# A change to a kernel

A Trainium2 kernel in Tile. Each change is traced through the code before it is run; then its result is given, and at the end why.

## The inputs

From the reference program:

~~~python
D_MODEL = 1024
BATCH = 1
SEQ = 2048
DEPTH = 1
DEC_BATCH = 8
DEC_SEQ = 4
PAST_LEN = 16384
PAGE_SIZE = 128
N_BRANCH = 4
BRANCH_W = D_MODEL // 2
CONV_W = 4
EPS = 1e-6
SSD_HEADDIM = 64
SSD_HEADS = BRANCH_W // SSD_HEADDIM
SSD_GROUPS = 2
SSD_RPG = SSD_HEADS // SSD_GROUPS
SSD_STATE = 64
SSD_CONV_CH = BRANCH_W + 2 * SSD_GROUPS * SSD_STATE
SSD_CHUNK = 128
S5_GROUP = 16
S5_GROUPS = BRANCH_W // S5_GROUP
S5_STATE = 64
ML_HEADS = 4
ML_HEADDIM = BRANCH_W // ML_HEADS
ML_CHUNK = 128
HG_HEADS = 4
HG_HEADDIM = BRANCH_W // HG_HEADS
HG_CHUNK = 64
IN_SPLITS = (BRANCH_W, SSD_CONV_CH, SSD_HEADS,
             BRANCH_W, BRANCH_W,
             BRANCH_W, BRANCH_W, BRANCH_W, ML_HEADS, ML_HEADS,
             BRANCH_W, BRANCH_W, BRANCH_W, BRANCH_W,
             N_BRANCH * D_MODEL)
D_IN = sum(IN_SPLITS)
kernel_name = "hybrid_ssd_s5_mlstm_hgrn2_decode_step"
F32 = jnp.float32
_first_inputs = setup_inputs
_narrow_inputs = setup_inputs
~~~

## The kernel

This version passes the check below. Parts that the changes do not touch are left out, as marked.

~~~python
import math
from contextlib import ExitStack
import numpy as np
import concourse.bass as bass
import concourse.tile as tile
from concourse import mybir
F = mybir.dt.float32
FR = mybir.dt.float32r
BF = mybir.dt.bfloat16
I32 = mybir.dt.int32
AF = mybir.ActivationFunctionType
OP = mybir.AluOpType
AX = mybir.AxisListType
PSUM = bass.MemoryType.PSUM
P = 128
NTOK = 2048
NS = 32
NB = 4
TB = 512
TX = TB + NS
RW = 3 + TB + 56
EPS = 1e-6
KT = 8
WIDX = dict(xbc=0, u=6, gate=10, cx=14, cz=18, co=22, df=26, di=30, dq=34, dg=38, merge=42)
CV = dict(nw=0, scw=8, scb=32, mcw=38, mcb=54, snw=58, mnw=62, msk=66, hnw=70, hlb=74)
NCV = 78
RVD = dict(b=0, alog=16, D=24)
NRV = 32
CO = dict(ident=0, tri=136, lvl=264, tris=648, ustrs=680, mbt=712, msb=968, mrow=976)
NCO = 984
class K:
    def __init__(self, tc, ctx, ins, outs, nblocks=NB, parts="ABCD"):
        self.tc, self.nc, self.ctx = tc, tc.nc, ctx
        self.i, self.o = ins, outs
        self.nblocks = nblocks
        self.parts = parts
        self.wcount = 0
    def pool(self, name, bufs, **kw):
        return self.ctx.enter_context(self.tc.tile_pool(name=name, bufs=bufs, **kw))
    def setup(self):
# ... lines 41 to 53 left out
        self.cst = cp.tile([P, NCO], F, name="cst")
        self.cv = cp.tile([P, NCV], F, name="cv")
        self.rv = cp.tile([P, NRV], F, name="rv")
        self.dq = getattr(nc, DQ)
        c = self.cst
        self.ident = c[:, 0:128]
# ... lines 60 to 66 left out
        self.ones = cp.tile([P, P], F, name="ones")
        nc.vector.memset(self.ones, 1.0)
    def late_consts(self):
        nc = self.nc
        nc.sync.dma_start(self.cst[:, 136:], self.i["cst"][:, 136:])
        nc.sync.dma_start(self.cv, self.i["cvec"])
        nc.sync.dma_start(self.rv, self.i["rvec"].partition_broadcast(P))
    def cvec(self, name, j, n=1):
        o = CV[name] + j
        return self.cv[:, o:o + n]
    def rsqrt(self, v, tag, m=P):
        nc = self.nc
        y = self.sp.tile([P, 5], F, tag=tag + "_y", name=tag + "_y", bufs=2)[:m, :v.shape[1]]
        t = self.sp.tile([P, 5], F, tag=tag + "_t", name=tag + "_t", bufs=2)[:m, :v.shape[1]]
        v = v[:m]
        nc.vector.tensor_scalar(t.bitcast(I32), v.bitcast(I32), 1, None, op0=OP.logical_shift_right)
        nc.vector.tensor_scalar(y.bitcast(I32), t.bitcast(I32), -1, 0x5F3759DF, op0=OP.mult, op1=OP.add)
        for _ in range(3):
            nc.vector.tensor_tensor(t, y, y, op=OP.mult)
            nc.vector.scalar_tensor_tensor(t, t, -0.5, v, op0=OP.mult, op1=OP.mult)
            nc.vector.scalar_tensor_tensor(y, t, 1.5, y, op0=OP.add, op1=OP.mult)
        return y
    def role(self, tag, name):
        return self.mp.tile([P, 645], F, tag="r" + tag, name=name, bufs=ROLES[tag])
    def psum(self, shape, name, dense=False):
        pool = self.pp if dense else self.pm
        t = pool.tile([P, 512], F, tag="pj" if dense else "mx", name=name)
        return t
    def wtile(self, src, width=1024):
# ... lines 96 to 98 left out
        raw = self.wp.tile([P, WW], F, tag="wraw", name=f"wraw{n}", bufs=WRB)[:, :width]
        nc.sync.dma_start(raw, src)
        hi = self.wp.tile([P, WW], FR, tag="whi", name=f"whi{n}", bufs=WHB)[:, :width]
        nc.scalar.copy(hi, raw)
        lo = self.wp.tile([P, WW], FR, tag="wlo", name=f"wlo{n}", bufs=WHB)[:, :width]
# ... lines 104 to 108 left out
    def slices(self, nb):
        return [(0, 272), (272, 272)] if nb == 0 else [(0, 512)]
    def chunks(self, nb):
        r = [(c, c * 128, 128) for c in range(4)]
        return r + [(4, 512, NS)] if nb == 0 else r
    def proj_cm(self, nb, widx, evac, name):
        nc = self.nc
        hi, lo = self.wtile(self.i["win"][widx])
        hi = hi.rearrange("p (k m) -> p k m", k=KT)
        lo = lo.rearrange("p (k m) -> p k m", k=KT)
        for (o, n) in self.slices(nb):
            ps = self.psum(None, f"pj_{name}_{nb}_{o}", True)[:, :n]
            for k in range(KT):
                nc.tensor.matmul(ps, hi[:, k], self.xhi[k][:, o:o + n], start=(k == 0), stop=False)
                nc.tensor.matmul(ps, hi[:, k], self.xlo[k][:, o:o + n], start=False, stop=False)
                nc.tensor.matmul(ps, lo[:, k], self.xhi[k][:, o:o + n], start=False, stop=(k == KT - 1))
            evac(ps, o, n)
    def proj_tm(self, nb, src, evac, name, width=256):
        nc = self.nc
        w = []
        for half in range(2):
            hi, lo = self.wtile(src[half], 4 * width)
            w.append((hi.rearrange("p (k m) -> p k m", k=4), lo.rearrange("p (k m) -> p k m", k=4)))
        for (c, o, m), ps in self.token_major(nb, w, self.xhi, self.xlo, f"pt_{name}_{nb}", width):
            evac(ps, c, m)
# ... lines 134 to 147 left out
    def x_stats(self, nb):
        nc = self.nc
        ss = self.sp.tile([P, 5], F, tag="xss", name=f"xss{nb}", bufs=2)
        for c in range(4):
            xt = self.tm.tile([P, 1280], F, tag="tm", name=f"xt{nb}_{c}", bufs=TMB)[:, :1024]
            nc.sync.dma_start(xt, self.i["x"][nb * TB + c * P:nb * TB + (c + 1) * P, :])
            nc.scalar.activation(xt, xt, AF.Square, accum_out=ss[:, c:c + 1])
        v = self.sp.tile([P, 5], F, tag="xv", name=f"xv{nb}", bufs=2)
        nc.vector.tensor_scalar(v[:, :4], ss[:, :4], 1.0 / 1024, EPS, op0=OP.mult, op1=OP.add)
        self.xrs = self.rsqrt(v[:, :4], "xr")
    def first_x(self):
# ... lines 159 to 161 left out
        for (c, o, m) in self.chunks(0):
            if c < 4:
                xt = self.tm.tile([P, 1280], F, tag="tm", name=f"xt0_{c}", bufs=TMB)[:, :1024]
            else:
                xt = self.wp.tile([P, WW], FR, tag="wlo", name="xt0_s", bufs=WHB).bitcast(F)[:, :1024]
# ... lines 167 to 170 left out
        new = lambda n: [self.xp.tile([P, TX], FR, tag=f"{n}{k}", name=f"{n}0_{k}") for k in range(KT)]
        self.xhi, self.xlo = new("xhi"), new("xlo")
        for (c, o, m) in self.chunks(0):
            xt = xts[c][:m]
            ss = self.sp.tile([P, 5], F, tag="xss", name=f"xss0_{c}", bufs=2)
            junk = self.wp.tile([P, WW], FR, tag="whi", name=f"xsq0_{c}", bufs=WHB).bitcast(F)[:m, :1024]
            nc.scalar.activation(junk, xt, AF.Square, accum_out=ss[:m, 0:1])
            v = self.sp.tile([P, 5], F, tag="xv", name=f"xv0_{c}", bufs=2)
# ... lines 179 to 191 left out
    def load_x(self, nb):
        nc = self.nc
        rs = self.xrs
        rb = self.cm.tile([P, TX], F, tag="cm", name=f"rb{nb}", bufs=CMB)
# ... lines 196 to 201 left out
        for k in range(KT):
            xr = self.cm.tile([P, TX], F, tag="t2", name=f"xr{nb}_{k}", bufs=T2B)[:, :TB]
            nc.sync.dma_start(xr, self.i["xT"][:, k, (nb - 1) * TB:nb * TB])
            hi = self.xp.tile([P, TX], FR, tag=f"xhi{k}", name=f"xhi{nb}_{k}")
            lo = self.xp.tile([P, TX], FR, tag=f"xlo{k}", name=f"xlo{nb}_{k}")
# ... lines 207 to 212 left out
    def small_gates(self, nb):
        nc = self.nc
        ncc = 5 if nb == 0 else 4
        G = self.G
        gt = self.cm.tile([P, TX], F, tag="t2", name=f"gt{nb}", bufs=T2B)
# ... lines 218 to 230 left out
        self.dt = self.sp.tile([P, 5, 8], F, tag="dt", name=f"dt{nb}", bufs=2)
# ... lines 232 to 237 left out
    def merge(self, nb, i, m, o, n, w, th):
        nc = self.nc
        gh, gl = w
        pg = self.psum(None, f"pg_{nb}_{i}_{m}_{o}", True)[:, :n]
        for k in range(KT):
            nc.tensor.matmul(pg, gh[:, k], self.xhi[k][:, o:o + n], start=(k == 0), stop=False)
            nc.tensor.matmul(pg, gh[:, k], self.xlo[k][:, o:o + n], start=False, stop=False)
            nc.tensor.matmul(pg, gl[:, k], self.xhi[k][:, o:o + n], start=False, stop=(k == KT - 1))
        nc.scalar.activation(th, pg, AF.Tanh, scale=0.5)
    def merge_w(self, i, m):
        gh, gl = self.wtile(self.i["win"][WIDX["merge"] + i * 8 + m])
        return gh.rearrange("p (k m) -> p k m", k=KT), gl.rearrange("p (k m) -> p k m", k=KT)
    def merge_first(self, nb, i):
        self.acc = []
        for m in range(8):
            self.acc.append(self.xp.tile([P, TX], F, tag=f"acc{m}", name=f"acc{nb}_{m}"))
            w = self.merge_w(i, m)
            for (o, n) in self.slices(nb):
                self.merge(nb, i, m, o, n, w, self.acc[m][:, o:o + n])
            yield
    def gates(self, nb, i, first, last):
        nc = self.nc
        if last:
            self.mhi = [self.cm.tile([P, TX], F, tag="cm", name=f"mhi{nb}_{m}", bufs=CMB).bitcast(FR) for m in range(8)]
# ... lines 262 to 264 left out
        for m in range(8):
# ... lines 266 to 271 left out
            for (o, n) in self.slices(nb):
                a = self.acc[m][:, o:o + n]
                if not first:
                    th = self.cm.tile([P, TX], F, tag="t2", name=f"gth_{nb}_{i}_{m}_{o}", bufs=T2B)[:, :n]
# ... lines 276 to 293 left out
    def out(self, nb):
# ... lines 295 to 297 left out
        ss = self.sp.tile([P, 4, 5], F, tag="oss", name=f"oss{nb}", bufs=1)
# ... lines 299 to 303 left out
        for nq in range(4):
            r = self.tm.tile([P, 5, 256], F, tag="tm", name=f"res{nb}_{nq}", bufs=TMB)
            cs = slice(nq * 256, (nq + 1) * 256)
            if end and nq % 2 == 0:
                fnw = self.cm.tile([P, TX], F, tag="cm", name=f"fnw{nb}_{nq}", bufs=CMB)[:, :512]
# ... lines 309 to 317 left out
            for (c, o, m), ps in self.token_major(nb, w, self.mhi, self.mlo, f"po_{nb}_{nq}", 256, ks):
                nc.vector.tensor_tensor(r[:m, c], r[:m, c], ps, op=OP.add)
                junk = self.sp.tile([P, 256], BF, tag="osq", name=f"osq{nb}_{nq}_{c}", bufs=1)[:m]
# ... lines 321 to 330 left out
        v = self.sp.tile([P, 5], F, tag="ov", name=f"ov{nb}", bufs=1)
        v2 = self.sp.tile([P, 5], F, tag="ov2", name=f"ov2{nb}", bufs=1)
# ... lines 333 to 337 left out
        fnw = self.wp.tile([P, WW], F, tag="wraw", name=f"fnw{nb}", bufs=WRB)[:, :1024]
# ... lines 339 to 347 left out
    def out_end(self, nb, nq, c, m, ss, res, fw):
# ... lines 349 to 354 left out
        elif nq == 3 and c in (1, 3, 4):
            lo = c - 1 if c < 4 else 4
            v = self.sp.tile([P, 5], F, tag="ov", name=f"ov{nb}_{c}", bufs=1)[:, :c + 1 - lo]
# ... lines 358 to 373 left out
    def new_y(self, nb, i, j):
        hi = self.yp.tile([P, TX], FR, tag="yh", name=f"yh{nb}_{i}_{j}", bufs=YB)
        lo = self.yp.tile([P, TX], FR, tag="yl", name=f"yl{nb}_{i}_{j}", bufs=YB)
        self.y.setdefault(i, ([], []))
        self.y[i][0].append(hi)
        self.y[i][1].append(lo)
        return hi, lo
    def conv_tile(self, nb, widx, halo, hin, hout, w, b, name, dst=None):
        nc = self.nc
        raw = self.cm.tile([P, RW], F, tag="raw", name=f"raw_{name}_{nb}", bufs=2)
# ... lines 384 to 389 left out
        def evac(ps, o, n):
            n1 = min(n, TB - o)
            nc.scalar.copy(raw[:, 3 + o:3 + o + n1], ps[:, :n1])
            if n1 < n:
                nc.scalar.copy(rs[:, :, 3:7], ps[:, n1:n].rearrange("p (b t) -> p b t", b=8))
        self.proj_cm(nb, widx, evac, name)
        nc.gpsimd.tensor_copy(halo, raw[:, TB:TB + 3])
        acc = self.cm.tile([P, TX], F, tag="cm", name=f"cv_{name}_{nb}", bufs=CMB)
# ... lines 398 to 405 left out
        T = TX if nb == 0 else TB
        th = self.cm.tile([P, TX], F, tag="t2", name=f"th_{name}_{nb}", bufs=T2B)
# ... lines 408 to 413 left out
    def ssd_setup(self):
        nc, cp = self.nc, self.cp
        self.ssd_halo = cp.tile([P, 6, 3], F, name="ssd_halo")
        self.ssd_hin = cp.tile([P, 6, 8, 3], F, name="ssd_hin")
        nc.sync.dma_start(self.ssd_hin, self.i["ssd_conv"])
        self.ssd_hout = self.ssd_hin
        self.ssd_h = cp.tile([P, 256], F, name="ssd_h")
        nc.vector.memset(self.ssd_h, 0.0)
        self.negA = cp.tile([P, 8], F, name="negA")
        nc.scalar.activation(self.negA, self.rv[:, 16:24], AF.Exp)
        nc.vector.tensor_scalar(self.negA, self.negA, -1.0, None, op0=OP.mult)
        self.Dh = cp.tile([P, 8], F, name="Dh")
        nc.vector.tensor_scalar(self.Dh, self.rv[:, 24:32], 0.5, None, op0=OP.mult)
    def ssd_inproj(self, nb):
        nc = self.nc
        self.xbc = []
        T = TX if nb == 0 else TB
        for j in range(6):
            dst = None
            if j == 5:
                self.CTm = [self.cm.tile([P, TX], F, tag="cm", name=f"CT{nb}_{g}", bufs=CMB) for g in range(2)]
# ... lines 435 to 442 left out
    def ssd_z(self, nb):
        nc = self.nc
        self.zs = []
        self.G = G = self.sp.tile([P, 5, 16], F, tag="G", name=f"G{nb}", bufs=2)
        if nb == 0:
            nc.vector.memset(G, 0.0)
        for q in range(2):
            zt = self.tm.tile([P, 5, 256], F, tag="tm", name=f"zs{nb}_{q}", bufs=TMB)
            def evac(ps, c, m, zt=zt, b=slice(8 * q, 8 * q + 8)):
                nc.scalar.activation(zt[:m, c], ps[:, :256], AF.Tanh, scale=0.5)
                nc.vector.scalar_tensor_tensor(zt[:m, c], zt[:m, c], 1.0, ps[:, :256], op0=OP.add, op1=OP.mult)
                nc.vector.tensor_tensor(G[:m, c, b], ps[:, 256:264], self.rv[:m, b], op=OP.add)
# ... lines 455 to 459 left out
    def ssd_core(self, nb, c, m):
# ... lines 461 to 465 left out
        D = [self.cm.tile([P, TX], F, tag="cm", name=f"D{nm}_{g}", bufs=CMB)[:m, :4 * m] for g in range(2)]
# ... lines 467 to 474 left out
        BT, CT = self.xbc[4][:, o:o + m], [t[:, o:o + m] for t in self.CTm]
# ... lines 476 to 478 left out
        Bt = self.mp.tile([P, P], F, tag="ssdB", name=f"Bt{nm}", bufs=2)[:m]
# ... lines 480 to 495 left out
    def ssd_intra(self, nb, c, m, D, xdt):
        nc = self.nc
        yi = self.psum(None, f"yi{nb}_{c}")[:m]
        for h in range(8):
            hs = slice(h * 64, (h + 1) * 64)
            nc.tensor.matmul(yi[:, hs], D[h // 4][:, h % 4], xdt[:, hs], start=True, stop=True)
        return yi
# ... lines 503 to 516 left out
    def ssd_y(self, nb, c, m, yi, yo, xs):
# ... lines 518 to 528 left out
        v = self.sp.tile([P, 5], F, tag="yv", name=f"yv{nm}", bufs=2)
# ... lines 530 to 534 left out
    def ssd_mix(self, nb):
        nc = self.nc
        ncc = 5 if nb == 0 else 4
        self.a_all = self.sp.tile([P, 5, 8], F, tag="a_all", name=f"a_all{nb}", bufs=1)
        self.dtq = self.sp.tile([P, 5, 8], F, tag="dtq", name=f"dtq{nb}", bufs=1)
# ... lines 540 to 543 left out
        self.ea = self.sp.tile([P, 5, 8], F, tag="ea", name=f"ea{nb}", bufs=1)
        self.nac = self.sp.tile([P, 5, 8], F, tag="nac", name=f"nac{nb}", bufs=1)
        dec = self.sp.tile([P, 4, 4], F, tag="dec", name=f"dec{nb}", bufs=1)
        self.arow = [self.dp.tile([32, P], F, tag="arow", name=f"arow{nb}", bufs=2)]
        rows = self.cm.tile([P, TX], F, tag="t2", name=f"ssdr{nb}", bufs=T2B)
# ... lines 549 to 559 left out
        self.dte = self.sp.tile([P, 5, 8], F, tag="dte", name=f"dte{nb}", bufs=1)
# ... lines 561 to 563 left out
        if nb == 0:
            self.arow.append(self.dp.tile([8, NS], F, name="arows"))
            nc.tensor.matmul(pe[:NS, 64:72], self.tris, self.a_all[:NS, 4], start=True, stop=True)
            nc.scalar.activation(self.ea[:NS, 4], pe[:NS, 64:72], AF.Exp)
            nc.vector.tensor_scalar(self.nac[:NS, 4], pe[:NS, 64:72], -1.0, None, op0=OP.mult)
            nc.tensor.transpose(pe[:8, 256:256 + NS], self.nac[:NS, 4], self.ident[:NS, :NS])
            nc.scalar.mul(rows[:8, P:P + NS], pe[:8, 256:256 + NS], -1.0)
            self.dq.dma_start(self.arow[1], rows[:8, P:P + NS])
        self.yss = self.sp.tile([P, 2, 5], F, tag="yss", name=f"yss{nb}", bufs=1)
# ... lines 573 to 583 left out
        for j in range(4):
# ... lines 585 to 587 left out
            for c in range(4):
                nc.tensor.transpose(pt[:, c * P:(c + 1) * P], yt[:, c], self.ident)
            self.split(hi[:, :TB], lo[:, :TB], pt, self.cvec("snw", j))
            if nb == 0:
                pt = self.psum(None, f"ypts{nb}_{j}")
                nc.tensor.transpose(pt[:, :NS], yt[:NS, 4], self.ident[:NS, :NS])
                self.split(hi[:, TB:], lo[:, TB:], pt[:, :NS], self.cvec("snw", j))
    def finish(self, nb, i):
        T = TX if nb == 0 else TB
        ts, scale = self.yt[i]
        for j, t in enumerate(ts):
            hi, lo = self.new_y(nb, i, j)
            self.split(hi[:, :T], lo[:, :T], t[:, :T], scale)
    def split(self, hi, lo, src, scale):
        nc = self.nc
        nc.scalar.mul(hi, src, scale)
        nc.vector.scalar_tensor_tensor(lo, src, scale, hi.bitcast(F), op0=OP.mult, op1=OP.subtract)
    def ssd_sample(self, nb):
        nc = self.nc
        a = self.a_all[:NS, 4]
        hh = [self.yp.tile([P, TX], F, tag="yh" if u < 2 else "yl", name=f"ssd_h0{u}", bufs=YB)[:, :512]
# ... lines 609 to 612 left out
        tmp = self.cm.tile([P, TX], F, tag="t2", name="ssd_tmp", bufs=T2B)
# ... lines 614 to 622 left out
        for g in range(2):
            gs = slice(g * 64, (g + 1) * 64)
            nc.scalar.activation(dec[gs], pe[gs, 64:128].rearrange("p (b h) -> p b h", b=8)[:, :, 4 * g:4 * g + 4], AF.Exp)
        D, xdt, xs, xde, Bt, CT = self.ssd_core(nb, 4, NS)
# ... lines 627 to 631 left out
        for u in range(2):
            Bm.append(self.role("f", f"Bm{u}")[:NS, :512].rearrange("p (h t) -> p h t", h=4))
            nc.vector.tensor_tensor(Bm[u], Bt.unsqueeze(1).to_broadcast([NS, 4, P]),
                                    self.msb[:, 4 * u:4 * u + 4].unsqueeze(2).to_broadcast([NS, 4, P]), op=OP.mult)
        yo = self.psum(None, "yos")[:NS]
        for g in range(2):
            gs = slice(g * 64, (g + 1) * 64)
            cs = slice(g * 256, (g + 1) * 256)
            for b in range(8):
                nc.tensor.matmul(yo[:, cs], Cm[:, g, b], hh[b // 2][:, b % 2], start=(b == 0), stop=(b == 7))
# ... lines 642 to 645 left out
        for b2 in range(4):
            st = self.psum(None, f"sts{b2}").rearrange("p (b n) -> p b n", b=2)
            for b in range(2):
                for g in range(2):
                    gs = slice(g * 64, (g + 1) * 64)
                    nc.tensor.matmul(st[gs, b], Bm[b2 // 2][:, (b2 % 2) * 2 + b, gs], xde[:, g * 256:(g + 1) * 256],
                                     start=True, stop=True)
# ... lines 653 to 656 left out
    def ssd_final(self):
        nc = self.nc
        h = self.role("b", "ssdhf")[:, :256]
        nc.vector.tensor_scalar(h, self.ssd_h, 2.0, None, op0=OP.mult)
        nc.sync.dma_start(self.o["p_ssd"], h)
        nc.sync.dma_start(self.o["p_ssd_conv"], self.ssd_halo)
    def hg_setup(self):
        nc, cp = self.nc, self.cp
        self.S = [cp.tile([P, P], F, name=f"hgS{h}") for h in range(4)]
# ... lines 666 to 668 left out
        e = cp.tile([P, 4], F, name="hg_e")
        r = cp.tile([P, 4], F, name="hg_r")
# ... lines 671 to 675 left out
        self.hgc = cp.tile([P, 4, 4], F, name="hgc")
# ... lines 677 to 679 left out
        nc.vector.tensor_scalar(self.hgc[:, 3], self.hgc[:, 1], -1.0, 1.0, op0=OP.mult, op1=OP.add)
    def lvl(self, l):
        o = CO["lvl"] + (l + 1) * 64
        return self.cst[:, o:o + 64].bitcast(I32)
    def silu2(self, nb, widx, name):
        nc = self.nc
        t = self.cm.tile([P, TX], F, tag="cm", name=f"{name}_{nb}", bufs=CMB)
        def evac(ps, o, n):
            nc.scalar.activation(t[:, o:o + n], ps, AF.Tanh, scale=0.5)
            nc.vector.scalar_tensor_tensor(t[:, o:o + n], t[:, o:o + n], 1.0, ps, op0=OP.add, op1=OP.mult)
        self.proj_cm(nb, widx, evac, name)
        return t
    def tm_copy(self, nb, widx, name):
        t = self.tm.tile([P, 5, 256], F, tag="tm", name=f"{name}_{nb}", bufs=TMB)
        self.proj_tm(nb, self.i["win"][widx:widx + 2], lambda ps, c, m: self.nc.scalar.copy(t[:m, c], ps), name)
        return t
    def hg_head(self, nb, h):
        nc = self.nc
        if h % 2 == 0:
# ... lines 699 to 701 left out
        T = TX if nb == 0 else TB
        nm = f"{nb}_{h}"
        f = self.cm.tile([P, TX], F, tag="cm", name=f"hf{nm}", bufs=CMB)
        k0 = self.cm.tile([P, TX], F, tag="cm", name=f"hk0{nm}", bufs=CMB)
        def evac(ps, o, n):
            th = self.cm.tile([P, TX], F, tag="t2", name=f"hth{nm}_{o}", bufs=T2B)[:, :n]
            nc.scalar.activation(th, ps, AF.Tanh, scale=0.5)
            c = lambda i: self.hgc[:, i, h:h + 1]
            nc.vector.tensor_scalar(f[:, o:o + n], th, c(0), c(1), op0=OP.mult, op1=OP.add)
            nc.vector.tensor_scalar(k0[:, o:o + n], th, c(2), c(3), op0=OP.mult, op1=OP.add)
        self.proj_cm(nb, WIDX["df"] + h, evac, f"hf{h}")
        yield
        q = self.silu2(nb, WIDX["dq"] + h, f"hq{h}")
        qC = self.cm.tile([P, TX], F, tag="cm", name=f"hqc{nm}", bufs=CMB)
        nc.vector.tensor_tensor(qC[:, :T], q[:, :T], f[:, :T], op=OP.mult)
        X1 = self.role(HXR, f"hx{nm}")
        kR = self.cm.tile([P, TX], F, tag="cm", name=f"hk{nm}", bufs=CMB)
        x1, q4, qC4 = [t[:, :T].rearrange("p (b u) -> p b u", u=4) for t in (X1, q, qC)]
        nc.gpsimd.tensor_copy(x1[:, :, 0:2], q4[:, :, 1::2])
        nc.scalar.copy(q[:, 1:T:2], qC[:, 1:T:2])
        nc.vector.tensor_tensor(qC[:, 1:T:2], qC[:, 1:T:2], f[:, 0:T:2], op=OP.mult)
        nc.scalar.copy(x1[:, :, 2:4], qC4[:, :, 2:4])
        nc.gpsimd.tensor_tensor(kR[:, 0:T:2], k0[:, 0:T:2], f[:, 1:T:2], op=OP.mult)
        nc.scalar.copy(kR[:, 1:T:2], k0[:, 1:T:2])
        Cn = self.role("c", f"hC{nm}")
        nc.vector.tensor_tensor(Cn[:, :T // 2], f[:, 0:T:2], f[:, 1:T:2], op=OP.mult)
# ... lines 728 to 730 left out
        yield
        c4 = lambda t: t[:, :512].rearrange("p (c t) -> p c t", c=4)
        att = c4(self.role("a", f"hatt{nm}"))
        atts = None
        if nb == 0:
            atts = self.sp.tile([NS, NS], F, tag="atts", name=f"hatts{h}", bufs=2)
        pa = self.psum(None, f"hpa{nm}_d")
        for c in range(4):
            cs = slice(c * P, (c + 1) * P)
            nc.tensor.matmul(pa[:, cs], k0[:, cs], q[:, cs], start=True, stop=True)
        mk = self.cst[:, CO["lvl"]:CO["lvl"] + P]
        nc.vector.tensor_tensor(att, c4(pa), mk.unsqueeze(1).to_broadcast([P, 4, P]), op=OP.mult)
        if nb == 0:
            pa = self.psum(None, f"hpa{nm}_ds")
            nc.tensor.matmul(pa[:NS, :NS], k0[:, TB:TX], q[:, TB:TX], start=True, stop=True)
            nc.vector.tensor_tensor(atts, pa[:NS, :NS], mk[:NS, :NS], op=OP.mult)
        for l in range(1, 7):
            m = 1 << l
            pa = self.psum(None, f"hpa{nm}_{l}")
            if l == 1:
                for c in range(4):
                    cs = slice(c * P, (c + 1) * P)
                    nc.tensor.matmul(pa[:, cs], kR[:, cs], X1[:, cs], start=True, stop=True)
                todo = [(att, pa, P)]
                if nb == 0:
                    ps = self.psum(None, f"hpa{nm}_s")
                    nc.tensor.matmul(ps[:NS, :NS], kR[:, TB:TX], X1[:, TB:TX], start=True, stop=True)
                    todo.append((atts, ps[:NS, :NS], NS))
                for (at, ps, w) in todo:
                    av, pv = at, ps
                    if w == P:
                        av, pv = at.rearrange("p c t -> p (c t)"), ps
                    n4 = (4 if w == P else 1, w // 4)
                    sp4 = lambda t: t.rearrange("p (c b u) -> p c b u", c=n4[0], u=4)
                    av, pv = sp4(av), sp4(pv)
                    mkd = self.ident[:w, :w].bitcast(I32).rearrange("p (b u) -> p b u", u=4)[:, :, 1::2]
                    mku = self.lvl(1)[:w, :w // 2].rearrange("p (b u) -> p b u", u=2)
                    bc = lambda t: t.unsqueeze(1).to_broadcast([w, n4[0], n4[1], 2])
                    nc.vector.copy_predicated(av[:, :, :, 1::2], bc(mkd), pv[:, :, :, 0:2])
                    nc.vector.copy_predicated(av[:, :, :, 2:4], bc(mku), pv[:, :, :, 2:4])
            elif m <= 16:
                b = 64 // m
                up = lambda t, n: t.rearrange("p (b u m) -> p b u m", u=2, m=m)[:, :n, 1]
                pv = pa[:, 0:256].rearrange("p (c b m) -> p c b m", c=4, m=m)
                for c in range(4):
                    o = c * P
                    nc.tensor.matmul(pv[:, c], kR[:, o:o + P], up(qC[:, o:o + P], b), start=True, stop=True)
                mk = self.lvl(l)
                av = att.rearrange("p c (b u m) -> p c b u m", u=2, m=m)[:, :, :, 1]
                nc.vector.copy_predicated(av, mk.rearrange("p (b m) -> p b m", m=m).unsqueeze(1)
                                          .to_broadcast([P, 4, b, m]), pv)
            else:
                pa = pa.rearrange("p (c t) -> p c t", c=4)
                for c in range(4):
                    o = c * P
                    for u in ((0, 64) if m == 32 else (0,)):
                        nc.tensor.matmul(pa[u:u + m, c, u + m:u + 2 * m], kR[:, o + u:o + u + m],
                                         qC[:, o + u + m:o + u + 2 * m], start=True, stop=True)
                for u in ((0, 64) if m == 32 else (0,)):
                    nc.scalar.copy(att[u:u + m, :, u + m:u + 2 * m], pa[u:u + m, :, u + m:u + 2 * m])
            if m > 2:
                n = TB // m if m > 4 else n
            nn = T if m <= 2 else TB
            b = nn // (2 * m)
            qv = qC[:, :nn].rearrange("p (b u m) -> p b u m", u=2, m=m)
            kv = kR[:, :nn].rearrange("p (b u m) -> p b u m", u=2, m=m)
            Cv = C[:, co:co + 2 * b].rearrange("p (b u) -> p b u", u=2)
            nc.vector.tensor_tensor(qv[:, :, 1], qv[:, :, 1], Cv[:, :, 0:1].to_broadcast([P, b, m]), op=OP.mult)
# ... lines 799 to 806 left out
        for c in range(4):
            nc.tensor.transpose(pk[:, c], kR[:, c * P:(c + 1) * P], self.ident)
        krt = c4(self.role("b", f"hkrt{nm}"))
        nc.scalar.copy(krt, pk)
        pd = self.psum(None, f"hpd{nm}").rearrange("p (c t) -> p c t", c=4)
        po = self.psum(None, f"hpo{nm}").rearrange("p (c t) -> p c t", c=4)
        S = self.S[h]
        for c in range(4):
            nc.tensor.matmul(pd[:, c], krt[:, c], v[:, c], start=True, stop=True)
        for c in range(4):
            nc.tensor.matmul(po[:, c], att[:, c], v[:, c], start=True, stop=False)
            nc.tensor.matmul(po[:, c], qC[:, c * P:(c + 1) * P], S, start=False, stop=True)
            nc.vector.scalar_tensor_tensor(S, S, C[:, co + c:co + c + 1], pd[:, c], op0=OP.mult, op1=OP.add)
        ncc = 5 if nb == 0 else 4
        on = self.role("e", f"hon{nm}").rearrange("p (c t) -> p c t", c=5)[:, :, 0:P]
        ss = self.sp.tile([P, 5], F, tag="hss", name=f"hss{nm}", bufs=2)
        if nb == 0:
            nc.vector.memset(ss, 1.0)
            pos = self.hg_sample(nb, h, v, atts, kR, qC, Cn[:, co4:co4 + T // 4][:, P:])
            nc.scalar.activation(on[:NS, 4], pos, AF.Square, accum_out=ss[:NS, 4:5])
        for c in range(4):
            nc.scalar.activation(on[:, c], po[:, c], AF.Square, accum_out=ss[:, c:c + 1])
        yield
        vv = self.sp.tile([P, 5], F, tag="hvv", name=f"hvv{nm}", bufs=2)
# ... lines 831 to 834 left out
        for c in range(4):
            nc.tensor.transpose(pt[:, c * P:(c + 1) * P], on[:, c], self.ident)
        nw = self.cvec("hnw", h)
        nc.vector.scalar_tensor_tensor(gs[:, :TB], pt, nw, gs[:, :TB], op0=OP.mult, op1=OP.mult)
        if nb == 0:
            nc.scalar.mul(on[:NS, 4], pos, rs[:NS, 4:5])
            pt = self.psum(None, f"hpts{nm}")
            nc.tensor.transpose(pt[:, :NS], on[:NS, 4], self.ident[:NS, :NS])
            nc.vector.scalar_tensor_tensor(gs[:, TB:TX], pt[:, :NS], nw, gs[:, TB:TX], op0=OP.mult, op1=OP.mult)
        self.yt.setdefault(3, ([], 0.5))[0].append(gs)
    def hg_sample(self, nb, h, v, atts, kR, qC, C4):
        nc = self.nc
        S0 = self.tm.tile([P, 1280], F, tag="tm", name=f"hS0{h}", bufs=TMB)[:, :1024].rearrange("p (b v) -> p b v", b=8)
        nc.sync.dma_start(S0, self.i["hgrn"][:, h])
        qk = self.role("d", f"hqm{h}")
        qm = qk[:, :256].rearrange("p (b t) -> p b t", b=8)
        nc.vector.tensor_tensor(qm, qC[:, TB:TX].unsqueeze(1).to_broadcast([P, 8, NS]), self.mbt, op=OP.mult)
        pos = self.psum(None, f"hpos{h}")[:NS, :P]
        nc.tensor.matmul(pos, atts, v[:NS, 4], start=True, stop=False)
        for b in range(8):
            nc.tensor.matmul(pos, qm[:, b], S0[:, b], start=False, stop=(b == 7))
        pk = self.psum(None, f"hpks{h}")[:NS, :P]
        nc.tensor.transpose(pk, kR[:, TB:TX], self.ident)
        kt = qk[:NS, 256:256 + P]
        nc.scalar.copy(kt, pk)
        nc.vector.tensor_tensor(S0, S0, C4.unsqueeze(2).to_broadcast([P, 8, P]), op=OP.mult)
        for u in range(2):
            pd = self.psum(None, f"hpds{h}_{u}").rearrange("p (b v) -> p b v", b=4)
            us = slice(4 * u, 4 * u + 4)
            vm = self.role("f", f"hvm{h}_{u}")[:NS, :512].rearrange("p (b t) -> p b t", b=4)
            nc.vector.tensor_tensor(vm, v[:NS, 4].unsqueeze(1).to_broadcast([NS, 4, P]),
                                    self.msb[:, us].unsqueeze(2).to_broadcast([NS, 4, P]), op=OP.mult)
            nc.tensor.matmul(pd, kt, vm, start=True, stop=True)
            nc.vector.tensor_tensor(S0[:, us], S0[:, us], pd, op=OP.add)
        nc.sync.dma_start(self.o["s_hgrn"][:, h], S0)
        return pos
    def hg_final(self):
        for h in range(4):
            self.nc.sync.dma_start(self.o["p_hgrn"][:, h], self.S[h])
    def ml_setup(self):
        nc, cp = self.nc, self.cp
        self.ml_halo = cp.tile([P, 4, 3], F, name="ml_halo")
        self.ml_hin = cp.tile([P, 4, 8, 3], F, name="ml_hin")
        nc.sync.dma_start(self.ml_hin, self.i["ml_conv"])
        self.ml_hout = self.ml_hin
        self.C = [cp.tile([P, 129], F, name=f"mlC{h}") for h in range(4)]
        for h in range(4):
            nc.gpsimd.memset(self.C[h], 0.0)
        self.mcar = cp.tile([4, 1], F, name="mcar")
        nc.vector.memset(self.mcar, 0.0)
        self.m0 = cp.tile([4, 8], F, name="m0")
        nc.sync.dma_start(self.m0, self.i["ml_m"])
        self.n0 = cp.tile([P, 4, 8], F, name="n0")
        nc.sync.dma_start(self.n0, self.i["ml_n"])
        ng = cp.tile([P, P + NS], F, name="neg")
        nc.sync.dma_start(ng, self.i["neg"])
        self.neg, self.negs = ng[:, :P], ng[:NS, P:]
        self.mlM = [self.dp.tile([P, P], F, name=f"mlM{h}") for h in range(4)]
        for h in range(4):
            wt = self.cm.tile([P, TX], F, tag="t2", name=f"mlwt{h}", bufs=T2B)[:, :2 * P]
# ... lines 895 to 897 left out
            m = self.cm.tile([P, TX], F, tag="t2", name=f"mlMs{h}", bufs=T2B)[:, :P]
            nc.scalar.copy(m, pm)
            nc.sync.dma_start(self.mlM[h], m)
        self.skh = cp.tile([P, 4], F, name="skh")
        nc.vector.tensor_scalar(self.skh, self.cv[:, CV["msk"]:CV["msk"] + 4], 0.5, None, op0=OP.mult)
    def ml_rows(self, nb):
        nc = self.nc
        T = TX if nb == 0 else TB
        row = lambda n: self.cm.tile([P, TX], F, tag="cm", name=f"{n}{nb}", bufs=CMB)
# ... lines 907 to 948 left out
        self.mlrd = self.dp.tile([4, TX], F, tag="mlrd", name=f"mlrd{nb}", bufs=2)
        self.dq.dma_start(self.mlrd[:, :T], r[:, :T])
        ncc = 5 if nb == 0 else 4
        self.mlc = self.sp.tile([P, 5, 3, 4], F, tag="mlc", name=f"mlc{nb}", bufs=2)
# ... lines 953 to 963 left out
        self.mcs = self.sp.tile([P, 48], F, tag="mcs", name=f"mcs{nb}", bufs=2)
# ... lines 965 to 969 left out
    def ml_head(self, nb, h):
        nc = self.nc
        T = TX if nb == 0 else TB
        if h % 2 == 0:
            self.so = self.tm.tile([P, 5, 256], F, tag="tm", name=f"so{h}_{nb}", bufs=TMB)
            def evac(ps, c, m, so=self.so):
                nc.scalar.activation(so[:m, c], ps, AF.Tanh, scale=0.5)
# ... lines 977 to 981 left out
        KS = 0.5 * P ** -0.5
        w = self.mp.tile([P, 3, P], F, tag="mlw", name=f"mlw{nm}", bufs=2)
# ... lines 984 to 991 left out
        q = self.cm.tile([P, TX], F, tag="cm", name=f"mq{nm}", bufs=CMB)
# ... lines 993 to 996 left out
        c4 = lambda t: t[:, :512].rearrange("p (c t) -> p c t", c=4)
        nc.gpsimd.memset(va[:, :, 128:129], 1.0)
        pv = self.psum(None, f"mpv{nm}").rearrange("p (c t) -> p c t", c=4)
# ... lines 1000 to 1008 left out
        W = c4(Wr)
        self.dq.dma_start(Wr[:, :512], self.mlrd[h, :TB].partition_broadcast(P))
        nc.gpsimd.tensor_tensor(W, W, self.neg.unsqueeze(1).to_broadcast([P, 4, P]), op=OP.add)
# ... lines 1012 to 1022 left out
        C = self.C[h]
# ... lines 1024 to 1042 left out
        d = self.sp.tile([P, 5], F, tag="mld", name=f"mld{nm}", bufs=2)
        st = self.sp.tile([P, 5, 6], F, tag="mlst", name=f"mlst{nm}", bufs=2)
        ag = self.sp.tile([P, 5, 2], F, tag="mlag", name=f"mlag{nm}", bufs=2)
# ... lines 1046 to 1059 left out
        vv = self.sp.tile([P, 5], F, tag="mlvv", name=f"mlvv{nm}", bufs=2)
# ... lines 1061 to 1076 left out
    def ml_sample(self, h, w, xc, xs, nd, KS):
        nc = self.nc
        ss = slice(TB, TX)
        C0 = self.tm.tile([P, 1280], F, tag="tm", name=f"mC0{h}", bufs=TMB)[:, :1032].rearrange("p (b v) -> p b v", b=8)
        nc.sync.dma_start(C0[:, :, 0:128], self.i["ml_C"][:, h])
        nc.gpsimd.tensor_copy(C0[:, :, 128], self.n0[:, h])
        qk = self.sp.tile([P, 2, NS], F, tag="mqks", name=f"mqks{h}", bufs=1)
# ... lines 1084 to 1090 left out
        pv = self.psum(None, f"mpvs{h}")[:NS]
        xm = self.sp.tile([P, NS], F, tag="mxs", name=f"mxs{h}", bufs=1)
# ... lines 1093 to 1096 left out
        W = self.sp.tile([NS, NS], F, tag="mWs", name=f"mWs{h}", bufs=1)
# ... lines 1098 to 1100 left out
        we = self.sp.tile([NS, 1], F, tag="mwe", name=f"mwe{h}", bufs=1)
# ... lines 1102 to 1109 left out
        nc.vector.tensor_tensor(qm, q.unsqueeze(1).to_broadcast([P, 8, NS]), self.mbt, op=OP.mult)
# ... lines 1111 to 1117 left out
        cs = self.mcs[:, 16 + h * 8:24 + h * 8]
        nc.vector.tensor_tensor(C0, C0, cs.unsqueeze(2).to_broadcast([P, 8, 129]), op=OP.mult)
# ... lines 1120 to 1132 left out
    def ml_final(self):
        nc = self.nc
        for h in range(4):
            wk = self.mp.tile([P, 3, P], F, tag="mlw", name=f"mlwf{h}", bufs=2)[:, 0]
            nc.sync.dma_start(wk, self.i["mlw"][h, :, 1])
            pc = self.psum(None, f"mlCf{h}")[:, :129]
            nc.tensor.matmul(pc, wk, self.C[h], start=True, stop=True)
            nc.scalar.mul(self.C[h], pc, 0.5 * P ** -0.5)
            nc.sync.dma_start(self.o["p_ml_Cn"][:, h], self.C[h])
        nc.sync.dma_start(self.o["p_ml_m"], self.mcar)
        nc.sync.dma_start(self.o["p_ml_conv"], self.ml_halo)
# ... lines 1144 to 1196 left out
        tt(cs, b, cq, op=OP.mult)
        tt(u, a, sq, op=OP.mult)
        tt(cs, cs, u, op=OP.subtract)
# ... lines 1200 to 1213 left out
    def s5_setup(self):
# ... lines 1215 to 1217 left out
        self.dT = [dp.tile([P, 1024], F, name=f"dT{q}") for q in range(4)]
        self.dLB = [dp.tile([P, 1024], F, name=f"dLB{q}") for q in range(4)]
        self.dLC = [dp.tile([P, 1024], F, name=f"dLC{q}") for q in range(4)]
        self.dTab = [dp.tile([P, 1024], F, name=f"dTab{q}") for q in range(4)]
        scr, Bc, Cc, Db = [self.xp.tile([P, TX], F, tag=f"acc{4 + u}", name=f"s5c{u}") for u in range(4)]
        tile = lambda n: self.cm.tile([P, TX], F, tag="cm", name=n, bufs=CMB)
        self.s5t = tile("s5t1"), tile("s5t2")
        self.nscr = 0
        def take():
            self.nscr += 1
            return scr[:, self.nscr * 16 - 16:self.nscr * 16]
# ... lines 1229 to 1238 left out
        sn, cs = t16("sn"), t16("cs")
        self.sincos(th, sn, cs)
        ar, ai = t16("ar"), t16("ai")
        tt(ar, mag, cs, op=OP.mult)
# ... lines 1243 to 1260 left out
        up = [pw[:, 128 * v:128 * v + 128].rearrange("p (g j) -> p g j", j=8) for v in range(2)]
# ... lines 1262 to 1270 left out
        self.a4 = cp.tile([P, 2, 32], F, name="s5a4")
# ... lines 1272 to 1275 left out
        av = self.a4.rearrange("p v (g w) -> p v g w", w=2)
# ... lines 1277 to 1280 left out
        self.Hc = cp.tile([P, 32], F, name="s5Hc")
# ... lines 1282 to 1293 left out
        self.r8 = cp.tile([P, 32], F, name="s5r8")
# ... lines 1295 to 1334 left out
        for q in range(4):
# ... lines 1336 to 1341 left out
            XB = [gcj(big("s5Xr")), gcj(big("s5Xi"))]
# ... lines 1343 to 1345 left out
            for h in range(2):
                LB = big(f"s5LB{h}_")
# ... lines 1348 to 1364 left out
            T = self.tm.tile([P, 1280], F, tag="tm", name=f"s5Tm{q}", bufs=TMB)[:, :1024]
# ... lines 1366 to 1376 left out
            LC = [gcj(big("s5Lr")), gcj(big("s5Li"))]
# ... lines 1378 to 1384 left out
    def s5_inproj(self, nb):
        nc = self.nc
        dram = lambda n, q, k: self.dp.tile([8, P, k], F, tag=f"s5{n}{q}", name=f"s5{n}{nb}_{q}", bufs=2)
# ... lines 1388 to 1393 left out
        for q in range(4):
            ut = self.cm.tile([P, TX], F, tag="cm", name=f"s5u{nb}_{q}", bufs=CMB)
            if nb == 0:
                us = self.cm.tile([P, TX], F, tag="t2", name=f"s5us{q}", bufs=T2B)[:, :128]
                nc.gpsimd.memset(us, 0.0)
            def evac(ps, o, n):
                n1 = min(n, TB - o)
                uv = ut[:, :TB].rearrange("p (j k) -> p j k", j=8)[:, :, o // 8:(o + n1) // 8]
                nc.scalar.copy(uv, ps[:, :n1].rearrange("p (k j) -> p j k", j=8))
                if n1 < n:
                    for v in range(2):
                        nc.scalar.copy(us[:, 96 * v:96 * v + 32].rearrange("p (j b) -> p j b", j=4),
                                       ps[:, n1:n].rearrange("p (b j) -> p j b", j=4))
# ... lines 1407 to 1412 left out
    def s5_quarter(self, nb, q):
# ... lines 1414 to 1420 left out
        U = self.role("a", f"s5U{nm}")[:, :640].rearrange("p (g k) -> p g k", g=8)
# ... lines 1422 to 1425 left out
        big = lambda nme: self.tm.tile([P, 1280], F, tag="tm", name=f"{nme}{nm}", bufs=TMB)[:, :1024]
        LB = big("s5b")
        self.dq.dma_start(LB, self.dLB[q])
        LB = LB.rearrange("p (g m) -> p g m", g=8)
# ... lines 1430 to 1432 left out
        E = []
# ... lines 1434 to 1455 left out
        inj = self.sp.tile([P, 8], F, tag="s5inj", name=f"s5inj{nm}", bufs=2)
# ... lines 1457 to 1461 left out
        H = self.role("f", f"s5H{nm}")[:, :584].rearrange("p (g k) -> p g k", g=8)
# ... lines 1463 to 1470 left out
        if samp:
            hn = self.sp.tile([P, 8, 8], F, tag="s5hn", name=f"s5hn{q}", bufs=1)
            hs = self.sp.tile([P, 8, 8], F, tag="s5hs", name=f"s5hs{q}", bufs=1)
# ... lines 1474 to 1484 left out
        for i in range(2):
# ... lines 1486 to 1495 left out
            th = self.cm.tile([P, TX], F, tag="t2", name=f"s5th{nm}_{i}", bufs=T2B)[:, :4 * n] \
# ... lines 1497 to 1505 left out
    def s5_out(self, nb):
        nc = self.nc
        T = TX if nb == 0 else TB
        m1, gh, gl = [], [], []
        self.yt[1] = (m1, 0.125)
        pv = lambda t: t[:, :TB].rearrange("p (j k) -> p k j", j=8)
# ... lines 1512 to 1514 left out
        for q in range(4):
            g = self.cm.tile([P, TX], F, tag="t2", name=f"s5gr{nb}_{q}", bufs=T2B)
# ... lines 1517 to 1519 left out
            hi = self.cm.tile([P, TX], F, tag="cm", name=f"s5gh{nb}_{q}", bufs=CMB).bitcast(FR)
            if q % 2 == 0:
                los = self.tm.tile([P, 1280], F, tag="tm", name=f"s5gl{nb}_{q}", bufs=TMB).bitcast(FR)
# ... lines 1523 to 1533 left out
        for m in range(4):
# ... lines 1535 to 1538 left out
            th = self.cm.tile([P, TX], F, tag="t2", name=f"s5sg{nb}_{m}", bufs=T2B)
# ... lines 1540 to 1551 left out
    def s5_final(self):
        self.nc.sync.dma_start(self.o["p_s5"], self.Hc)
    def setups(self):
        self.ssd_setup()
        self.ml_setup()
        self.hg_setup()
# ... lines 1558 to 1584 left out
    def finals(self):
        self.ssd_final()
        self.hg_final()
        self.ml_final()
        self.s5_final()
def steps(order):
    for s in order.split():
        name, n = (s.split("*") + ["1"])[:2]
        for _ in range(int(n)):
            yield name
ORDER0 = ('z*2 i x*3 z w u x*3 u*2 w S u S*4 M S M S w S*5 M w*6 q2*2 q0 M q0*2 q1 M*4 q1 g0*8 q1 q2 q3 o q3*2 o*6 r*2 m0*2 o m1*2 f1 m0*2 m1 m0*2 g1*2 m1*2 m2 m3 m2*2 g1 m2*2 g1*2 m2 h0 h1 h0 m3*2 g1 m3 g1 h0 g1 h1 h0*3 m3 h1 f2 h1 g2 h1 g2*3 h0 g2 h1 g2 h2*6 h3*4 g2 h2 h3 g2 h3 f3 g3*8 O*2 s l*4 O l O l*3 O')
ORDER = ('u x u z q0*2 x u q0 z q1*2 M z u x*3 q2*2 x q1 M*2 q3*3 M S M*2 q2 S*2 M S*7 o r M m0 r o m0 m1 m0*2 o m0 g0 m1 g0*2 m1 m0 g0 h0 m1 g0*3 o m1 m2 m3 m2 o m2 g0 m2 o*3 f1 m2 m3 g1 m2 h1 g1*3 m3*2 g1*4 h0 s m3 f2 h0*2 g2 h1 h0*2 h1*2 g2 h0 h1 g2 h1 h2*4 h3*2 h2 g2*2 h2 h3*2 h2 g2*2 h3 g2 h3 f3 g3*8 O l*4 O l*4 O*3')
WW = 1056
DQ = "sync"
TMB = 4
CMB = 13
T2B = 3
ROLES = dict(a=2, b=1, c=1, d=1, e=1, f=2)
YB = 4
WRB = 3
WHB = 3
LOD = 640
PPB = 3
HXR = "f"
# ... lines 1609 to 1628 left out
def neg_consts():
    c = np.zeros((P, P + NS), np.float32)
    r, q = np.arange(P), np.arange(NS)
    c[:, :P] = np.where(r[:, None] > r[None, :], -1e30, 0.0)
    ok = (q[:, None] // 4 == q[None, :] // 4) & (q[:, None] <= q[None, :])
    c[:NS, P:] = np.where(ok, 0.0, -1e30)
    return c
def cols_cm(w):
    n = w.shape[1] // P
    return w.reshape(-1, P, n, P).transpose(2, 1, 0, 3).reshape(n, P, -1)
def cols_tm(w, m=256):
    n = w.shape[1] // m
    return w.reshape(2, 4, P, n, m).transpose(3, 0, 2, 1, 4).reshape(n * 2, P, 4 * m)
def chan(v):
    v = v.reshape(v.shape[:-1] + (-1, P))
    return np.moveaxis(np.moveaxis(v, -1, 0), -1, 1)
# ... lines 1645 to 1688 left out
OUTS = dict(y=(NTOK + NS, 1024), p_ssd_conv=(P, 6, 3), s_ssd_conv=(P, 6, 8, 3), p_ssd=(P, 256), s_ssd=(P, 8, 256),
# ... lines 1690 to 1714 left out
_ORDER = ("y_prompt y_sample p_ssd_conv s_ssd_conv p_ssd s_ssd p_s5_re s_s5_re p_s5_im s_s5_im p_ml_conv s_ml_conv "
          "p_ml_C s_ml_C p_ml_n s_ml_n p_ml_m s_ml_m p_hgrn s_hgrn").split()
def kernel(**inputs):
# ... lines 1718 to 1721 left out
    for name, a in layout(inputs).items():
        arrays[f"in_{name}_dram"] = a
        ins[name] = nc.dram_tensor(f"in_{name}_dram", a.shape, mybir.dt.from_np(a.dtype), kind="ExternalInput").ap()
    for name, shape in OUTS.items():
        outs[name] = nc.dram_tensor(f"out_{name}_dram", shape, F, kind="ExternalOutput").ap()
# ... lines 1727 to 1733 left out
~~~

## The check

Each version is built for the chip and then run in the instruction-level simulator with its race detector on. The run must end, and the outputs must be finite and agree with the reference within bounds. A version can fail by a data race, a semaphore race, a deadlock, NaN or inf, wrong values, a read of memory that it has not written, or a refusal by the build. The simulator fills memory that was never written with NaN and refuses most reads of bytes that still belong to an earlier tile. Tile gives a tile its slot at its first write; tiles of one tag take their slots in the order in which the code first writes them, while other ready work may be reordered; a deadlock over slots is found when the kernel is built. The race detector takes semaphore waits and drains, with what follows from them, as order. Queue order serves between TensorE's matmuls and transposes, except in the row-tile case below; on another engine it does not order a compute instruction's write after an earlier compute instruction's read, whatever the distance. It also counts as data races, when nothing orders them, two engines on one PSUM bank and 32-partition quadrant, reads included; two matmuls from different row tiles of one tiling mode into one bank and quadrant; and two Pool instructions in which different Q7 cores both read or both write the same 16 partitions, the cores being counted from each operand's start partition. A wait on an engine's compute instruction covers its earlier compute instructions. Most reads of SBUF or PSUM bytes last written under another tensor's name are refused, padding included.

## Change 1, to the kernel above

~~~diff
--- before.py
+++ after.py
@@ -695,6 +695,7 @@
         return t
     def hg_head(self, nb, h):
         nc = self.nc
+        LH = (0, 64)
         if h % 2 == 0:
             self.hv = self.tm_copy(nb, WIDX["di"] + h, f"hv{h}")
             yield
@@ -735,11 +736,16 @@
         if nb == 0:
             atts = self.sp.tile([NS, NS], F, tag="atts", name=f"hatts{h}", bufs=2)
         pa = self.psum(None, f"hpa{nm}_d")
+        mk = self.cst[:, CO["lvl"]:CO["lvl"] + P]
         for c in range(4):
-            cs = slice(c * P, (c + 1) * P)
-            nc.tensor.matmul(pa[:, cs], k0[:, cs], q[:, cs], start=True, stop=True)
-        mk = self.cst[:, CO["lvl"]:CO["lvl"] + P]
-        nc.vector.tensor_tensor(att, c4(pa), mk.unsqueeze(1).to_broadcast([P, 4, P]), op=OP.mult)
+            for u in LH:
+                cs = slice(c * P + u, c * P + u + 64)
+                nc.tensor.matmul(pa[u:u + 64, cs], k0[:, cs], q[:, cs], start=True, stop=True)
+        nc.vector.memset(att[64:128, :, 0:64], 0.0)
+        for u in LH:
+            us = slice(u, u + 64)
+            nc.vector.tensor_tensor(att[us, :, us], c4(pa)[us, :, us],
+                                    mk[us, us].unsqueeze(1).to_broadcast([64, 4, 64]), op=OP.mult)
         if nb == 0:
             pa = self.psum(None, f"hpa{nm}_ds")
             nc.tensor.matmul(pa[:NS, :NS], k0[:, TB:TX], q[:, TB:TX], start=True, stop=True)
@@ -749,36 +755,38 @@
             pa = self.psum(None, f"hpa{nm}_{l}")
             if l == 1:
                 for c in range(4):
-                    cs = slice(c * P, (c + 1) * P)
-                    nc.tensor.matmul(pa[:, cs], kR[:, cs], X1[:, cs], start=True, stop=True)
-                todo = [(att, pa, P)]
+                    for u in LH:
+                        cs = slice(c * P + u, c * P + u + 64)
+                        nc.tensor.matmul(pa[u:u + 64, cs], kR[:, cs], X1[:, cs], start=True, stop=True)
+                todo = [(att[u:u + 64, :, u:u + 64], c4(pa)[u:u + 64, :, u:u + 64], u, 64) for u in LH]
                 if nb == 0:
                     ps = self.psum(None, f"hpa{nm}_s")
                     nc.tensor.matmul(ps[:NS, :NS], kR[:, TB:TX], X1[:, TB:TX], start=True, stop=True)
-                    todo.append((atts, ps[:NS, :NS], NS))
-                for (at, ps, w) in todo:
-                    av, pv = at, ps
-                    if w == P:
-                        av, pv = at.rearrange("p c t -> p (c t)"), ps
-                    n4 = (4 if w == P else 1, w // 4)
-                    sp4 = lambda t: t.rearrange("p (c b u) -> p c b u", c=n4[0], u=4)
-                    av, pv = sp4(av), sp4(pv)
-                    mkd = self.ident[:w, :w].bitcast(I32).rearrange("p (b u) -> p b u", u=4)[:, :, 1::2]
-                    mku = self.lvl(1)[:w, :w // 2].rearrange("p (b u) -> p b u", u=2)
+                    todo.append((atts.unsqueeze(1), ps[:NS, :NS].unsqueeze(1), 0, NS))
+                for (at, ps, u, w) in todo:
+                    n4 = (4 if w == 64 else 1, w // 4)
+                    sp4 = lambda t: t.rearrange("p c (b u) -> p c b u", u=4)
+                    av, pv = sp4(at), sp4(ps)
+                    mkd = self.ident[u:u + w, u:u + w].bitcast(I32).rearrange("p (b u) -> p b u", u=4)[:, :, 1::2]
+                    mku = self.lvl(1)[u:u + w, u // 2:(u + w) // 2].rearrange("p (b u) -> p b u", u=2)
                     bc = lambda t: t.unsqueeze(1).to_broadcast([w, n4[0], n4[1], 2])
                     nc.vector.copy_predicated(av[:, :, :, 1::2], bc(mkd), pv[:, :, :, 0:2])
                     nc.vector.copy_predicated(av[:, :, :, 2:4], bc(mku), pv[:, :, :, 2:4])
             elif m <= 16:
-                b = 64 // m
+                b = 32 // m
                 up = lambda t, n: t.rearrange("p (b u m) -> p b u m", u=2, m=m)[:, :n, 1]
                 pv = pa[:, 0:256].rearrange("p (c b m) -> p c b m", c=4, m=m)
                 for c in range(4):
-                    o = c * P
-                    nc.tensor.matmul(pv[:, c], kR[:, o:o + P], up(qC[:, o:o + P], b), start=True, stop=True)
-                mk = self.lvl(l)
+                    for u in LH:
+                        o = c * P + u
+                        nc.tensor.matmul(pv[u:u + 64, c, u // 64 * b:u // 64 * b + b], kR[:, o:o + 64],
+                                         up(qC[:, o:o + 64], b), start=True, stop=True)
+                mk = self.lvl(l).rearrange("p (b m) -> p b m", m=m)
                 av = att.rearrange("p c (b u m) -> p c b u m", u=2, m=m)[:, :, :, 1]
-                nc.vector.copy_predicated(av, mk.rearrange("p (b m) -> p b m", m=m).unsqueeze(1)
-                                          .to_broadcast([P, 4, b, m]), pv)
+                for u in LH:
+                    us, bs = slice(u, u + 64), slice(u // 64 * b, u // 64 * b + b)
+                    nc.vector.copy_predicated(av[us, :, bs], mk[us, bs].unsqueeze(1).to_broadcast([64, 4, b, m]),
+                                              pv[us, :, bs])
             else:
                 pa = pa.rearrange("p (c t) -> p c t", c=4)
                 for c in range(4):
~~~

### Trace

1. The hunks, all in `hg_head`.
- Hunk 1 adds the constant `LH = (0, 64)`.
- Hunk 2 (level 0, PSUM tile `hpa{nm}_d`, tag "mx"): one 128×128 matmul per chunk becomes two 64×64 ones into `pa[u:u+64, cs]`. It adds `memset(att[64:128, :, 0:64], 0.0)`. The masked multiply now writes only `att[us, :, us]`.
- Hunk 3a (l=1): the same split of the matmuls. `todo` holds two diagonal blocks plus `atts`. The masks `mkd` and `mku` are sliced by `u`.
- Hunk 3b (l=2,3,4): `b = 32 // m`, two matmuls per chunk, and `copy_predicated` per half.
- No pool tag, tile size or `bufs` changes, and there is no hand-written semaphore.

2. Level 0 matmuls. For c=0, u=0: `cs` = 0:64, output partitions 0:64. For c=0, u=64: `cs` = 64:128, partitions 64:128. For c=2, u=64: columns 320:384. For c=3, u=64: columns 448:512, the end of the 512-column tile. `k0[:, cs]` is [128,64], so K=128 and M=64, and `q[:, cs]` gives N=64. Is this a row-tile conflict? The Trainium skill, "TensorE: Matmul & The Clock Gate", says the row position follows the operands' start partition and the column position follows the output's start partition. It also says matmuls start and end in program order. Both inputs start at partition 0 over all 128 rows, so only the column tile differs (0 or 64, both allowed positions), and queue order serves. Every matmul has `start=True, stop=True`, so clearing written-bits disturbs no open group.

3. Level 0 reads of PSUM. `c4(pa)[us, :, us]` is partition range `us`, columns c·128+u to c·128+u+64. These are the blocks step 2 wrote and nothing more. There is one PSUM input. The one SBUF input `mk[us, us]` starts on partition u, as do the output and the PSUM operand. The moved `mk` line still precedes the sample multiply that uses `mk[:NS, :NS]`.

4. Who writes `att`? It is a fresh tile from `self.role("a", ...)`, tag "ra", 2 slots, so nothing in it is valid under the name `hatt{nm}` until written. Before the change, the full multiply wrote all [128,4,128]. By quarter, per chunk, after the change:
- [0:64, 0:64]: written by the multiply, u=0.
- [64:128, 64:128]: written by the multiply, u=64.
- [64:128, 0:64]: written by the new memset.
- [0:64, 64:128]: not written at level 0. The question is whether a later level writes it before any read.

5. Level 1. `at = att[u:u+64, :, u:u+64]` has shape [64,4,64], and `sp4` makes it [64,4,16,4], with `n4 = (4, 16)`. `mkd` is the identity block [64,64], reshaped to [64,16,4], then `1::2` gives [64,16,2]. `mku = lvl(1)[u:u+64, u//2:(u+64)//2]` takes columns 0:32 or 32:64. The old form was `[:128, :64]` with b=32, and groups 16..31 (tokens 64..127) sat in columns 32:64, so the slices agree. The sample case has u=0, w=32, `n4 = (1, 8)`, and `atts.unsqueeze(1)` is [32,1,32], reshaped to [32,1,8,4]. The masks are `ident[0:32, 0:32]` and `lvl(1)[0:32, 0:16]`, as before. The destinations in `att` are diagonal blocks that step 4 shows written. PSUM reads stay on the blocks the level 1 matmuls wrote. The quarter [0:64, 64:128] is untouched here.

6. Levels 2 to 4. m=4 gives b=8, m=8 gives b=4, m=16 gives b=2. In `pv = pa[:, 0:256]` with c=4, each chunk has 64 columns, so its b axis is 64/m = 16, 8, 4, which is twice the new `b`. `up(qC[:, o:o+64], b)`: 64/(2m) = 8, 4, 2 groups, all taken, 32 columns. For u=0 the output is groups 0:b, for u=64 groups b:2b. At m=16, c=3, u=64: o=448, PSUM columns 192+32 = 224:256 on partitions 64:128. `av` has 128/(2m) = 2b groups, and `bs` = b:2b covers tokens 64..127. `mk` from `lvl(l)` has 64/m = 2b groups. The counts agree. Was anything lost off the diagonal? A level-m pair lies inside one 2m ≤ 32 block, hence inside one half. The writes land in `att[us]` at columns inside `us`. The later line `b = nn // (2 * m)` reassigns `b` before its next use.

7. Levels 5 and 6 (unchanged `else` branch). m=32, u in (0, 64): `nc.scalar.copy(att[u:u+m, :, u+m:u+2*m], ...)` writes [0:32, 32:64] and [64:96, 96:128], both inside diagonal blocks. `range(1, 7)` ends at l=6, m=64, with u in `(0,)`: the matmul writes `pa[0:64, c, 64:128]`, and the copy writes `att[0:64, :, 64:128]` for all four chunks, without a predicate. That is the missing quarter, written in full.

8. Is that quarter read before l=6? The `copy_predicated` destinations in `att` of steps 5 and 6 lie only in the diagonal blocks. The printed reader of the whole tile is `nc.tensor.matmul(po[:, c], att[:, c], v[:, c], start=True, stop=False)`, after the loop. By then all four quarters are written under `hatt{nm}`. Lines 799 to 806 of `hg_head` are left out.

9. Values. In the old code [0:64, 64:128] was overwritten by the same l=6 copy, so its earlier contents never mattered. [64:128, 0:64] holds key index greater than query index. Levels 5 and 6 place their scores at rows below columns, so `att` is causal as [key, query] and this quarter has to be zero for a result that passes. The mask constants come from `consts`, which is left out. The memset supplies 0.0 there.

10. Neighbours on VectorE. The memset is the first write of `att` and takes its "ra" slot. It stands at the same place in code order as the old first write, with no other "ra" tile written between, so the order within the tag is kept. It no longer depends on the `hpa{nm}_d` matmuls, and it waits only for release of an earlier "ra" tile. The memset and the two multiplies write disjoint regions. In `copy_predicated` the mask, destination and PSUM source all start on partition u. The Trainium skill, "VectorE: DVE Perf Modes", warns of a refusal or a hang when SBUF inputs start on different partitions, and here they match. Operand ranks stay at four dimensions. All accesses go through tiles, so Tile places the waits, including those per PSUM bank between TensorE writes and VectorE reads.

11. Weighing. No printed line gives a fault: shapes agree, PSUM reads stay on written blocks, and no space is added. The riskiest new access is the read `att[:, c]` over the quarter [0:64, :, 64:128] that level 0 no longer writes. The l=6 line `nc.scalar.copy(att[u:u + m, :, u + m:u + 2 * m], ...)` with u=0, m=64 closes it. The version should pass.

Verdict before the run: it passes the check (chance of passing: 88 in 100).

### Result

The version passed the check. It also gave the right result on a Trainium2 chip.

## Why change 1 passed

A near version read memory that it had not written, or went out of bounds:

~~~text
RuntimeError: Attempt to read data for psum tensor hpa0_0_d_7040 (id: 317) accessed memory that's potentially conflicting with
  - mpq0_3_6426 (line 93, 
~~~

From that version to this one:

~~~diff
--- before.py
+++ after.py
@@ -742,6 +742,9 @@
                 cs = slice(c * P + u, c * P + u + 64)
                 nc.tensor.matmul(pa[u:u + 64, cs], k0[:, cs], q[:, cs], start=True, stop=True)
-        nc.vector.memset(att, 0.0)
-        nc.vector.copy_predicated(att, mk.bitcast(I32).unsqueeze(1).to_broadcast([P, 4, P]), c4(pa))
+        nc.vector.memset(att[64:128, :, 0:64], 0.0)
+        for u in LH:
+            us = slice(u, u + 64)
+            nc.vector.tensor_tensor(att[us, :, us], c4(pa)[us, :, us],
+                                    mk[us, us].unsqueeze(1).to_broadcast([64, 4, 64]), op=OP.mult)
         if nb == 0:
             pa = self.psum(None, f"hpa{nm}_ds")
@@ -756,23 +759,20 @@
                         cs = slice(c * P + u, c * P + u + 64)
                         nc.tensor.matmul(pa[u:u + 64, cs], kR[:, cs], X1[:, cs], start=True, stop=True)
-                todo = [(att, pa, P)]
+                todo = [(att[u:u + 64, :, u:u + 64], c4(pa)[u:u + 64, :, u:u + 64], u, 64) for u in LH]
                 if nb == 0:
                     ps = self.psum(None, f"hpa{nm}_s")
                     nc.tensor.matmul(ps[:NS, :NS], kR[:, TB:TX], X1[:, TB:TX], start=True, stop=True)
-                    todo.append((atts, ps[:NS, :NS], NS))
-                for (at, ps, w) in todo:
-                    av, pv = at, ps
-                    if w == P:
-                        av, pv = at.rearrange("p c t -> p (c t)"), ps
-                    n4 = (4 if w == P else 1, w // 4)
-                    sp4 = lambda t: t.rearrange("p (c b u) -> p c b u", c=n4[0], u=4)
-                    av, pv = sp4(av), sp4(pv)
-                    mkd = self.ident[:w, :w].bitcast(I32).rearrange("p (b u) -> p b u", u=4)[:, :, 1::2]
-                    mku = self.lvl(1)[:w, :w // 2].rearrange("p (b u) -> p b u", u=2)
+                    todo.append((atts.unsqueeze(1), ps[:NS, :NS].unsqueeze(1), 0, NS))
+                for (at, ps, u, w) in todo:
+                    n4 = (4 if w == 64 else 1, w // 4)
+                    sp4 = lambda t: t.rearrange("p c (b u) -> p c b u", u=4)
+                    av, pv = sp4(at), sp4(ps)
+                    mkd = self.ident[u:u + w, u:u + w].bitcast(I32).rearrange("p (b u) -> p b u", u=4)[:, :, 1::2]
+                    mku = self.lvl(1)[u:u + w, u // 2:(u + w) // 2].rearrange("p (b u) -> p b u", u=2)
                     bc = lambda t: t.unsqueeze(1).to_broadcast([w, n4[0], n4[1], 2])
                     nc.vector.copy_predicated(av[:, :, :, 1::2], bc(mkd), pv[:, :, :, 0:2])
                     nc.vector.copy_predicated(av[:, :, :, 2:4], bc(mku), pv[:, :, :, 2:4])
             elif m <= 16:
-                b = 64 // m
+                b = 32 // m
                 up = lambda t, n: t.rearrange("p (b u m) -> p b u m", u=2, m=m)[:, :n, 1]
                 pv = pa[:, 0:256].rearrange("p (c b m) -> p c b m", c=4, m=m)
@@ -780,10 +780,12 @@
                     for u in LH:
                         o = c * P + u
-                        nc.tensor.matmul(pv[u:u + 64, c, u // (2 * m):u // (2 * m) + b // 2], kR[:, o:o + 64],
-                                         up(qC[:, o:o + 64], b // 2), start=True, stop=True)
-                mk = self.lvl(l)
+                        nc.tensor.matmul(pv[u:u + 64, c, u // 64 * b:u // 64 * b + b], kR[:, o:o + 64],
+                                         up(qC[:, o:o + 64], b), start=True, stop=True)
+                mk = self.lvl(l).rearrange("p (b m) -> p b m", m=m)
                 av = att.rearrange("p c (b u m) -> p c b u m", u=2, m=m)[:, :, :, 1]
-                nc.vector.copy_predicated(av, mk.rearrange("p (b m) -> p b m", m=m).unsqueeze(1)
-                                          .to_broadcast([P, 4, b, m]), pv)
+                for u in LH:
+                    us, bs = slice(u, u + 64), slice(u // 64 * b, u // 64 * b + b)
+                    nc.vector.copy_predicated(av[us, :, bs], mk[us, bs].unsqueeze(1).to_broadcast([64, 4, b, m]),
+                                              pv[us, :, bs])
             else:
                 pa = pa.rearrange("p (c t) -> p c t", c=4)
~~~

The split matmuls `nc.tensor.matmul(pa[u:u + 64, cs], k0[:, cs], q[:, cs], ...)` fill only two 64×64 blocks per chunk. Partitions 0:64 × columns 64:128 and partitions 64:128 × columns 0:64 of each chunk stay unwritten in the PSUM tile. The deciding rule comes from the message: most reads of bytes that still belong to an earlier tile are refused, this one among them.

The near version had the same split matmuls but read the whole tile with `copy_predicated(att, ..., c4(pa))`. The message names `hpa0_0_d_7040`, the level 0 tile of block 0, head 0, and `mpq0_3_6426`, likely the earlier holder of that "mx" slot. The message as printed does not name the instruction, but that `copy_predicated` is the only reader of this tile in the near version, so its mask did not excuse the read. In the original kernel the full-width read was safe because `pa[:, cs]` covered all 128×128.

This version reads `c4(pa)[us, :, us]`, exactly the written blocks. Hunks 2 and 3 narrow the same kind of full read at level 1 (`todo`) and levels 2 to 4 (`pv[us, :, bs]`); a failure there was not run.

Since `att` is no longer written whole, the memset covers `[64:128, :, 0:64]` and the l=6 `nc.scalar.copy` covers `[0:64, :, 64:128]`, both before `matmul(po[:, c], att[:, c], ...)`.

The trace in hindsight. Step 3 decided it: the PSUM read `c4(pa)[us, :, us]` matches the blocks written in step 2, and steps 5 and 6 show the same for levels 1 to 4. Steps 4, 7 and 8 closed the coverage of `att`. Step 11 ranked the `att[:, c]` read as riskiest; the near run points at the PSUM read. 

Step 8 rested on a left-out stretch of `hg_head`, and step 9 on masks from left-out `consts`. The pass settles both for the checked inputs: no read of unwritten `att` occurred, and zero is right for the lower-left quarter.

To carry over. When a matmul is split so that it writes only some blocks of its PSUM tile, narrow every reader to those blocks, predicated copies included. Then list, block by block, who writes the SBUF destination before its first full read.
